# A change to a kernel

A Trainium2 kernel in Tile for eight cores. Each change is traced through the code before it is run; then its result is given, and at the end why.

## The inputs

From the reference program:

~~~python
D_MODEL = 1024
BATCH = 1
SEQ = 2048
DEPTH = 1
CHUNK = 64
N_META = 16
N_MIXERS = 3
POOL_WINDOWS = (2, 4, 8, 16)
N_POOL_GROUPS = len(POOL_WINDOWS)
POOL_GROUP = D_MODEL // N_POOL_GROUPS
N_HEADS = 8
HEAD_DIM = D_MODEL // N_HEADS
KV_LATENT = D_MODEL // 4
IDX_HEADS = 8
IDX_DIM = 64
TOPK_MAX = 256
Q_BLOCK = 128
CONV_WIDTH = 3
D_FF = -(-8 * D_MODEL // (3 * 256)) * 256
B_PROJ = D_MODEL + KV_LATENT + IDX_HEADS * IDX_DIM + IDX_DIM + IDX_HEADS
ALPHA = (2.0 * DEPTH) ** 0.25
BETA = (8.0 * DEPTH) ** -0.25
LN_EPS = 1e-5
kernel_name = "hybrid_pool_dsa_shortconv_deepnorm_trunk"
_drawn_inputs = setup_float32
def setup_float32(seed: int = 0) -> dict:
    key = jax.random.key(0)
    ks = iter(jax.random.split(key, 32))
    n_a, n_b, n_c = _n_of_kind(0), _n_of_kind(1), _n_of_kind(2)
    def nrm(shape, scale):
        return jax.random.normal(next(ks), shape, jnp.float32) * scale
    def near_one(shape):
        return 1.0 + nrm(shape, 0.02)
    d = D_MODEL
    return {
        "x": nrm((BATCH, SEQ, d), 1.0),
        "meta": nrm((N_META, d), 1.0),
        "a_w_in": nrm((n_a, d, d), d ** -0.5),
        "a_w_group": nrm((n_a, N_POOL_GROUPS, POOL_GROUP, POOL_GROUP), POOL_GROUP ** -0.5),
        "a_scale": near_one((n_a, d)),
        "a_w_out": nrm((n_a, d, d), BETA * d ** -0.5),
        "b_w_in": nrm((n_b, d, B_PROJ), d ** -0.5),
        "b_w_uk": nrm((n_b, N_HEADS, HEAD_DIM, KV_LATENT), HEAD_DIM ** -0.5),
        "b_w_uv": nrm((n_b, N_HEADS, KV_LATENT, HEAD_DIM), KV_LATENT ** -0.5),
        "b_w_out": nrm((n_b, d, d), BETA * d ** -0.5),
        "c_w_in": nrm((n_c, d, 3 * d), d ** -0.5),
        "c_conv": nrm((n_c, CONV_WIDTH, d), CONV_WIDTH ** -0.5),
        "c_w_out": nrm((n_c, d, d), BETA * d ** -0.5),
        "ln_mix_g": near_one((DEPTH, d)),
        "ln_mix_b": nrm((DEPTH, d), 0.02),
        "ffn_w_gu": nrm((DEPTH, d, 2 * D_FF), d ** -0.5),
        "ffn_w_down": nrm((DEPTH, D_FF, d), BETA * D_FF ** -0.5),
        "ln_ffn_g": near_one((DEPTH, d)),
        "ln_ffn_b": nrm((DEPTH, d), 0.02),
    }
def setup_float32(seed=0):
    import zlib
    import numpy as np
    out = dict(_drawn_inputs(seed))
    spreads = {}
    factors = {'meta': 8.0, 'a_scale': 6.832, 'ln_mix_b': 2.743, 'ln_ffn_g': 2.882, 'ln_ffn_b': 2.903}
    for name, (base, spread) in spreads.items():
        noise = np.random.default_rng([zlib.crc32(name.encode()), seed]).standard_normal(out[name].shape)
        drawn = base * np.exp(spread * noise) if base else spread * noise
        out[name] = __import__('jax').numpy.asarray(drawn.astype(out[name].dtype))
    for name, factor in factors.items():
        out[name] = (out[name] * factor).astype(out[name].dtype)
    return out
def setup_inputs():
    return {k: jnp.asarray(v).astype(jnp.bfloat16) for k, v in setup_float32(0).items()}
~~~

## The kernel

This version passes the check below.

~~~python
import concourse.bass as bass
from concourse import mybir
from concourse.libnrt import PhysicalAddress, get_fabric, logical_to_physical_core_id
from concourse.masks import make_identity
F32 = mybir.dt.float32
BF16 = mybir.dt.bfloat16
ACT = mybir.ActivationFunctionType
ALU = mybir.AluOpType
ACTE = mybir.EngineType.Activation
DVE = mybir.EngineType.DVE
PE = mybir.EngineType.PE
POOL = mybir.EngineType.Pool
SP = mybir.EngineType.SP
D = 1024
FF = 2816
NJ = FF // 128
TOK = 256
HALO = 16
W = HALO + TOK
ALPHA = 2.0 ** 0.25
EPS = 1e-5 / ALPHA**2
WINDOWS = (2, 4, 8, 16)
GROUP_ORDER = (3, 2, 1, 0)
JBLOCKS = tuple((j, j + 2) for j in range(0, NJ, 2))
SPLIT_J = 8
CH = 32
NCH = TOK // CH
QC = D // 4
FOLDED = 4
SPLIT = 64
EVERY = tuple(range(8))
ARRIVALS = (
    ((0, 1), EVERY),
    ((2, 3), EVERY),
    ((4,), EVERY),
    ((5,), EVERY),
    ((6,), (0, 1, 2, 3, 4, 5, 6)),
    ((6,), (7,)),
    ((7,), (1, 2)),
    ((7,), (3, 4, 5, 6)),
    ((7,), (7,)),
)
def input_shard_spec():
    return {}
class Peers:
    def __init__(self, arm):
        self.me = arm.logical % 8
        first = arm.logical - self.me
        self.pa = [
            PhysicalAddress.from_phys(logical_to_physical_core_id(first + r, arm.node_id_4), node_id=arm.node_id_4)
            for r in range(8)
        ]
    def mask(self, src, dst):
        a, b = self.pa[src], self.pa[dst]
        return get_fabric().get_dma_mask(a.rid, int(a.se_id), b.rid, int(b.se_id))
    def send(self, cc, dst, pieces, sem):
        to = self.pa[dst]
        cc.remote_dma_fused(
            [
                bass.RemoteDMATransfer(
                    dma_engine_mask=self.mask(self.me, dst),
                    pieces=[
                        ([bass.Src(i)], [bass.Dst(o, rid=to.rid, pnc=to.pnc, write_sem=sem.sem)]) for i, o in pieces
                    ],
                )
            ]
        )
    def gathered(self, ranks):
        return sum(self.mask(r, 0).bit_count() for r in ranks)
def kernel(tc, ins, outs):
    nc = tc.nc
    out = outs[0][0]
    x, meta = ins["x"][0], ins["meta"]
    w_in, w_grp, w_out = ins["a_w_in"][0], ins["a_w_group"][0], ins["a_w_out"][0]
    w_gu, w_dn = ins["ffn_w_gu"][0], ins["ffn_w_down"][0]
    with (
        tc.sbuf_pool(name="keep", bufs=1) as keep,
        tc.psum_pool(name="psA", bufs=4) as psA,
        tc.psum_pool(name="psD", bufs=4) as psD,
        tc.manual_schedule(engines={PE, ACTE, DVE, SP, POOL}),
    ):
        gu = keep.tile([128, 8, 2, FF], BF16, name="gu")
        recv = [
            [keep.tile([128, 2 * D if (c, b) == (NCH - 1, 0) else D], BF16, name=f"recv{c}_{b}") for b in range(2)]
            for c in range(NCH)
        ]
        h1T = keep.tile([128, 8, TOK], BF16, name="h1T")
        ident = keep.tile([128, 128], BF16, name="ident")
        pair = keep.tile([128, CH], F32, name="pair")
        mask = keep.tile([128, 4, 6], F32, name="mask")
        cols = keep.tile([128, 24], F32, name="cols")
        res = keep.tile([128, NCH - 1, QC], BF16, name="res")
        g1q = keep.tile([128, QC], BF16, name="g1q")
        b1q = keep.tile([128, QC], BF16, name="b1q")
        scratch = tc.dram_tile([TOK, D], BF16, name="scratch")
        g2q = keep.tile([128, QC], BF16, name="g2q")
        b2q = keep.tile([128, QC], BF16, name="b2q")
        half_neg = keep.tile([128, 1], F32, name="half_neg")
        eps = keep.tile([128, 1], F32, name="eps")
        n1 = keep.tile([128, 2, D], BF16, name="n1")
        warm = n1[:, 0, 0:128]
        sc, lncol = cols[:, 0:8], cols[:, 8:24]
        nc.vector.memset(warm, 0.0)
        nc.vector.memset(half_neg[:], -0.5)
        nc.vector.memset(eps[:], EPS)
        def warm_up(n):
            for _ in range(n):
                ps = psA.tile([128, 512], F32, name="pa")
                nc.tensor.matmul(ps[:].rearrange("p (r c) -> p r c", r=4), warm, warm.unsqueeze(1).broadcast_to([128, 4, 128]), start=True, stop=True)
        with (
            tc.sbuf_pool(name="stats", bufs=3) as stats,
            tc.collective(replica_groups=[list(range(8))], shared_outs=[r[:] for rs in recv for r in rs], sems=len(ARRIVALS)) as cc,
        ):
            with tc.sbuf_pool(name="mix", bufs=1) as mix:
                xn = mix.tile([128, 2, D], BF16, name="xn")
                hal = mix.tile([128, 128], BF16, name="hal")
                win = mix.tile([128, 8, D], BF16, name="win")
                wg = mix.tile([128, 4, 2, 256], BF16, name="wg")
                wo = mix.tile([128, 8, D], BF16, name="wo")
                xT = mix.tile([128, 8, W], BF16, name="xT")
                vT = mix.tile([128, 8, TOK], BF16, name="vT")
                yT = mix.tile([128, 8, TOK], BF16, name="yT")
                vecs = mix.tile([128, 128], BF16, name="vecs")
                ones = mix.tile([128, 1], BF16, name="ones")
                def load_win(engine, g, k):
                    c = slice(256 * g, 256 * g + 256)
                    engine.dma_start(
                        win[:, k, c], w_in[128 * k.start : 128 * k.stop, c].rearrange("(k p) c -> p k c", p=128)
                    )
                dummy = stats.tile([128, 1], F32, name="dummy")
                nc.scalar.activation(dummy[:], half_neg[:], ACT.Silu)
                for arm in tc.SwitchCoreId([SP]):
                    first = TOK * (arm.logical % 8)
                    own = x[first : first + TOK, :].rearrange("(t p) c -> p t c", t=2)
                    nc.sync.dma_start(xn[:, :, 0:512], own[:, :, 0:512])
                    halo = x[first - HALO : first, :] if first else meta[:, :]
                    nc.sync.dma_start(hal[:], halo.rearrange("t (d c) -> (t d) c", d=8))
                    load_win(nc.sync, GROUP_ORDER[0], slice(0, 4))
                    nc.sync.dma_start(xn[:, :, 512:1024], own[:, :, 512:1024])
                load_win(nc.sync, GROUP_ORDER[0], slice(4, 8))
                make_identity(nc, ident[:])
                nc.gpsimd.memset(vecs[:], 0.0)
                for g in GROUP_ORDER[1:]:
                    load_win(nc.sync, g, slice(0, 4))
                    load_win(nc.sync, g, slice(4, 8))
                nc.sync.dma_start(wg[:], w_grp.rearrange("g (k p) e -> p g k e", p=128))
                for i, v in enumerate((ins["a_scale"][0], ins["ln_mix_g"][0], ins["ln_mix_b"][0])):
                    nc.gpsimd.dma_start(vecs[8 * i : 8 * i + 8, :], v.rearrange("(k p) -> k p", p=128))
                for k, c in (
                    (slice(4, 8), slice(0, 512)),
                    (slice(0, 4), slice(0, 512)),
                    (slice(4, 8), slice(512, 768)),
                    (slice(0, 4), slice(512, 768)),
                    (slice(4, 8), slice(768, 1024)),
                    (slice(0, 4), slice(768, 1024)),
                ):
                    nc.sync.dma_start(
                        wo[:, k, c], w_out[128 * k.start : 128 * k.stop, c].rearrange("(k p) c -> p k c", p=128)
                    )
                for a, b in JBLOCKS:
                    for s in range(2):
                        nc.sync.dma_start(
                            gu[:, :, s, 128 * a : 128 * b],
                            w_gu[:, FF * s + 128 * a : FF * s + 128 * b].rearrange("(k p) c -> p k c", p=128),
                        )
                nc.vector.memset(ones[:], 1.0)
                def x_transposed(ds):
                    for d in ds:
                        ps = psA.tile([128, 512], F32, name="pa")
                        for t in range(2):
                            nc.tensor.matmul(
                                ps[:, 128 * t : 128 * t + 128],
                                xn[:, t, 128 * d : 128 * d + 128],
                                ident[:],
                                start=True,
                                stop=True,
                            )
                        if d % 2:
                            nc.vector.tensor_copy(xT[:, d, HALO:W], ps[:, 0:TOK])
                        else:
                            nc.scalar.copy(xT[:, d, HALO:W], ps[:, 0:TOK])
                warm_up(5)
                x_transposed(range(0, 1))
                ps = psD.tile([128, 512], F32, name="d")
                nc.tensor.matmul(ps[:, 0:128], hal[:], ident[:], start=True, stop=True)
                nc.vector.tensor_copy(xT[:, :, 0:HALO], ps[:, 0:128].rearrange("p (t d) -> p d t", d=8))
                x_transposed(range(1, 4))
                with tc.sbuf_pool(name="pool_tmp", bufs=2) as tmp:
                    def sheet(name, g, bufs=2):
                        flat = tmp.tile([128, 2 * W], F32, name=name, bufs=bufs)
                        flat = flat[:, 0 : 2 * (WINDOWS[g] + TOK)]
                        return flat, flat.rearrange("p (c t) -> p c t", c=2)
                    def project(g):
                        w = WINDOWS[g]
                        flat, u = sheet("u", g, 4)
                        first = g == GROUP_ORDER[0]
                        ups = [(psD if first else psA).tile([128, 512], F32, name="d" if first else "pa") for c in range(2)]
                        for lo, hi in ((0, 4), (4, 8)) if g in GROUP_ORDER[:2] else ((0, 8),):
                            for c, ps in enumerate(ups):
                                m = 2 * g + c
                                for k in range(lo, hi):
                                    nc.tensor.matmul(
                                        ps[:, 0 : w + TOK],
                                        win[:, k, 128 * m : 128 * m + 128],
                                        xT[:, k, HALO - w : W],
                                        start=k == 0,
                                        stop=k == 7,
                                    )
                                if hi == 8:
                                    nc.scalar.copy(u[:, c, :], ps[:, 0 : w + TOK])
                                elif first and c == 0:
                                    x_transposed(range(4, 8))
                        return flat, u
                    def summed(g, fu, between=None):
                        w = WINDOWS[g]
                        flat, u = fu
                        fa, a = sheet("a", g)
                        fb, b = sheet("b", g)
                        if w == 4:
                            nc.vector.tensor_tensor(a[:, :, 2 : w + TOK], u[:, :, 2 : w + TOK], u[:, :, 1 : w + TOK - 1], ALU.add)
                            between()
                            nc.vector.tensor_tensor(b[:, :, w : w + TOK], a[:, :, w : w + TOK], a[:, :, w - 2 : w + TOK - 2], ALU.add)
                        else:
                            nc.vector.tensor_tensor_scan(fa, ones[:].broadcast_to([128, 2 * (w + TOK)]), flat, 0.0, ALU.mult, ALU.add)
                            nc.gpsimd.tensor_tensor(b[:, :, w : w + TOK], a[:, :, w : w + TOK], a[:, :, 0:TOK], ALU.subtract)
                        return b
                    def pooled(g, fu, b):
                        w = WINDOWS[g]
                        nc.vector.scalar_tensor_tensor(
                            vT[:, 2 * g : 2 * g + 2, :],
                            b[:, :, w : w + TOK],
                            1.0 / w,
                            fu[1][:, :, w : w + TOK],
                            ALU.mult,
                            ALU.subtract,
                        )
                    def group(g):
                        for e in range(2):
                            m = 2 * g + e
                            ps = psA.tile([128, 512], F32, name="pa")
                            for k in range(2):
                                nc.tensor.matmul(
                                    ps[:, 0:TOK],
                                    wg[:, g, k, 128 * e : 128 * e + 128],
                                    vT[:, 2 * g + k, :],
                                    start=k == 0,
                                    stop=k == 1,
                                )
                            if m == 1:
                                nc.vector.tensor_scalar(yT[:, m, :], ps[:, 0:TOK], sc[:, m : m + 1], None, ALU.mult)
                            else:
                                nc.scalar.mul(yT[:, m, :], ps[:, 0:TOK], sc[:, m : m + 1])
                    korder = [2 * g + c for g in GROUP_ORDER for c in range(2)]
                    st1 = [stats.tile([128, 18 - 6 * t], F32, name=f"st1_{t}") for t in range(2)]
                    zs = [[(psD.tile([128, 512], F32, name="d"), 512 * h, 512) for h in range(2)] for t in range(2)]
                    zs[0][1:] = [
                        (zs[0][1][0], 512, 256),
                        (psA.tile([128, 512], F32, name="pa"), 768, 256),
                    ]
                    def mixed(t, h, lo, hi):
                        z, at, n = zs[t][h]
                        for i in range(lo, hi):
                            k = korder[i]
                            nc.tensor.matmul(
                                z[:, 0:n],
                                yT[:, k, 128 * t : 128 * t + 128],
                                wo[:, k, at : at + n],
                                start=i == 0,
                                stop=i == 7,
                            )
                    def measured(t, h):
                        z, at, n = zs[t][h]
                        nc.vector.tensor_tensor(z[:, 0:n], z[:, 0:n], xn[:, t, at : at + n], ALU.add)
                        nc.vector.bn_stats(st1[t][:, 6 * h : 6 * h + 6], z[:, 0:n])
                    u3 = project(3)
                    b3 = summed(3, u3)
                    u2 = project(2)
                    b2 = summed(2, u2)
                    pooled(3, u3, b3)
                    u1 = project(1)
                    ps = psA.tile([128, 512], F32, name="pa")
                    nc.tensor.matmul(ps[:, 0:24], vecs[:], ident[:, 0:24], start=True, stop=True)
                    nc.vector.tensor_scalar(sc[:, 0:2], ps[:, 0:2], 0.5 / ALPHA, None, ALU.mult)
                    nc.vector.tensor_scalar(sc[:, 2:8], ps[:, 2:8], 1.0 / ALPHA, None, ALU.mult)
                    nc.vector.tensor_copy(lncol, ps[:, 8:24])
                    b1 = summed(1, u1, lambda: pooled(2, u2, b2))
                    pooled(1, u1, b1)
                    u0 = project(0)[1]
                    nc.vector.tensor_tensor(vT[:, 0:2, :], u0[:, :, 1 : TOK + 1], u0[:, :, 2 : TOK + 2], ALU.subtract)
                    group(3)
                    group(2)
                    mixed(0, 0, 0, 1)
                    group(1)
                    mixed(0, 0, 1, 2)
                    mixed(0, 0, 2, 4)
                    group(0)
                    mixed(0, 0, 4, 8)
                    measured(0, 0)
                    mixed(0, 1, 0, 8)
                    measured(0, 1)
                    mixed(0, 2, 0, 8)
                    measured(0, 2)
                def deviation(t):
                    mv = stats.tile([128, 2], F32, name="mv")
                    nc.vector.bn_aggr(mv[:], st1[t][:])
                    ve = stats.tile([128, 1], F32, name="ve")
                    rstd = stats.tile([128, 1], F32, name="rstd")
                    nc.vector.tensor_scalar(ve[:], mv[:, 1:2], EPS, None, ALU.add)
                    nc.gpsimd.tensor_tensor(rstd[:], ve[:], half_neg[:], ALU.pow)
                    return mv[:, 0:1], rstd
                def normed(t, mu, rstd):
                    nb = stats.tile([128, 1], F32, name="nb")
                    nc.vector.scalar_tensor_tensor(nb[:], mu, -1.0, rstd[:], ALU.mult, ALU.mult)
                    for z, at, n in zs[t]:
                        o = n1[:, t, at : at + n]
                        if at == 0:
                            nc.scalar.activation(o, z[:, 0:n], ACT.Identity, bias=nb[:], scale=rstd[:])
                        else:
                            nc.vector.tensor_scalar(o, z[:, 0:n], mu, rstd[:], ALU.subtract, ALU.mult)
                def half(cols, t):
                    return cols.rearrange("p (c i) -> p i c", c=NCH)[:, 16 * t : 16 * t + 16, :]
                def transposed(t):
                    places = {}
                    for ds in ((4, 5, 6), (0, 1, 2, 3), (7,)):
                        ps = psD.tile([128, 512], F32, name="d") if t else psA.tile([128, 512], F32, name="pa")
                        for i, d in enumerate(ds):
                            places[d] = ps[:, 128 * i : 128 * i + 128]
                    for d in (4, 5, 0, 1, 2, 3, 6, 7):
                        nc.tensor.matmul(
                            places[d], n1[:, t, 128 * d : 128 * d + 128], ident[:], start=True, stop=True
                        )
                    for d in (4, 0, 5, 1, 6, 2, 3, 7):
                        o = half(h1T[:, d, :], t)
                        src = places[d].rearrange("p (i c) -> p i c", c=NCH)
                        g, b = lncol[:, d : d + 1], lncol[:, 8 + d : 9 + d]
                        if d in (4, 5, 6):
                            nc.vector.tensor_scalar(o, src, g, b, ALU.mult, ALU.add)
                        else:
                            nc.scalar.activation(o, src, ACT.Identity, bias=b, scale=g)
                normed(0, *deviation(0))
                mixed(1, 0, 0, 8)
                mixed(1, 1, 0, 4)
                transposed(0)
                measured(1, 0)
                mixed(1, 1, 4, 8)
                measured(1, 1)
                stats_b = deviation(1)
            with (
                tc.sbuf_pool(name="ffn", bufs=1, reuse_waits="tile") as ffn,
                tc.sbuf_pool(name="ffn2", bufs=3, reuse_waits="tile") as ffn2,
            ):
                aT = ffn.tile([128, NJ, TOK], BF16, name="aT")
                wd = ffn.tile([128, NJ, D], BF16, name="wd")
                for a, b in JBLOCKS[:-3] + tuple((j, j + 1) for j in range(NJ - 6, NJ)):
                    nc.sync.dma_start(
                        wd[:, a:b, :], w_dn[128 * a : 128 * b, :].rearrange("(k p) c -> p k c", p=128)
                    )
                def gate_up(j, t=None):
                    n = TOK if t is None else 128
                    def take(cols):
                        if t is None:
                            return cols
                        return cols.rearrange("p (c i) -> p c i", c=NCH)[:, :, 16 * t : 16 * t + 16]
                    ps = psA.tile([128, 512], F32, name="pa")
                    half_sums = [ps[:, 0:n], ps[:, n : 2 * n]]
                    order = [(s, k) for s in range(2) for k in range(8)]
                    if t is not None and j == 0:
                        half_sums[1] = psD.tile([128, 512], F32, name="d")[:, 0:n]
                        order = [(s, k) for k in (0, 1, 4, 2, 5, 3, 6, 7) for s in range(2)]
                    for s, k in order:
                        nc.tensor.matmul(
                            half_sums[s],
                            gu[:, k, s, 128 * j : 128 * j + 128],
                            take(h1T[:, k, :]),
                            start=k == 0,
                            stop=k == 7,
                        )
                    sg = ffn2.tile([128, TOK], F32, name="sg")
                    gate, up, act = sg[:, 0:n], half_sums[1], take(aT[:, j, :])
                    nc.scalar.activation(gate, ps[:, 0:n], ACT.Silu)
                    if t is not None:
                        gate, up = (a.rearrange("p (c i) -> p c i", c=NCH) for a in (gate, up))
                    nc.vector.scalar_tensor_tensor(act, up, 1.0 / ALPHA, gate, ALU.mult, ALU.mult)
                for j in range(SPLIT_J):
                    if j == 2:
                        normed(1, *stats_b)
                    if j == SPLIT_J - 3:
                        transposed(1)
                    gate_up(j, 0)
                def quartered(*pairs):
                    for quarter, v in pairs:
                        for q in range(4):
                            nc.gpsimd.dma_start(
                                quarter[CH * q : CH * q + CH, :], v[0:1, QC * q : QC * q + QC].broadcast_to([CH, QC])
                            )
                nc.gpsimd.dma_start(scratch.rearrange("(t p) d -> p t d", t=2), n1[:])
                quartered((g1q, ins["ln_mix_g"]), (b1q, ins["ln_mix_b"]))
                for q in range(4):
                    nc.gpsimd.dma_start(
                        res[CH * q : CH * q + CH, :, :],
                        scratch.rearrange("(i c) (q d) -> q i c d", c=NCH, q=4)[q, :, 0 : NCH - 1, :],
                    )
                quartered((g2q, ins["ln_ffn_g"]), (b2q, ins["ln_ffn_b"]))
                for c in range(NCH - 1):
                    hg = ffn2.tile([128, QC], F32, name="hg")
                    nc.gpsimd.tensor_tensor(hg[:], res[:, c, :], g1q[:], ALU.mult)
                    nc.gpsimd.tensor_tensor(res[:, c, :], hg[:], b1q[:], ALU.add)
                for j in range(SPLIT_J):
                    gate_up(j, 1)
                for j in range(SPLIT_J, NJ):
                    gate_up(j)
                nc.vector.memset(mask[:], 0.0)
                for b in range(4):
                    nc.vector.memset(mask[CH * b : CH * b + CH, b, :], 1.0)
                for b in range(1, 4):
                    nc.vector.tensor_tensor(
                        pair[:], pair[:] if b > 1 else ident[:, 0:CH], ident[:, CH * b : CH * b + CH], ALU.add
                    )
                nc.scalar.activation(dummy[:], eps[:], ACT.Sqrt)
                rows = out.rearrange("(r i c) d -> c (r i) d", c=NCH, i=CH)
                zc = [None] * NCH
                def down(c, lo, hi):
                    tok = slice(CH * c, CH * c + CH)
                    if lo == 0:
                        zc[c] = psD.tile([128, 512], F32, name="d")
                    z = zc[c]
                    for k in range(lo, hi):
                        for q in range(4):
                            nc.tensor.matmul(
                                z[CH * q : CH * q + CH, 0:QC],
                                aT[:, k, tok],
                                wd[:, k, QC * q : QC * q + QC],
                                start=k == 0,
                                stop=k == NJ - 1,
                            )
                def residual(c):
                    for i in range(2):
                        for q in range(4):
                            nc.tensor.matmul(
                                zc[c][CH * q : CH * q + CH, 128 * i : 128 * i + 128],
                                h1T[:, 2 * q + i, CH * c : CH * c + CH],
                                ident[:],
                                start=False,
                                stop=False,
                            )
                sts, mr, n2 = [None] * NCH, [None] * NCH, [None] * NCH
                def folded(c, st):
                    for b in range(1, 4):
                        nc.gpsimd.tensor_copy(st[0:CH, b, :], st[CH * b : CH * b + CH, 0, :])
                    mr[c] = stats.tile([128, 2], F32, name="mr")
                    std = stats.tile([128, 1], F32, name="std")
                    yield
                    nc.vector.bn_aggr(mr[c][0:CH, :], st[0:CH].rearrange("p b s -> p (b s)"))
                    nc.scalar.activation(std[0:CH, :], mr[c][0:CH, 1:2], ACT.Sqrt, bias=eps[0:CH, :])
                    nc.vector.reciprocal(mr[c][0:CH, 1:2], std[0:CH, :])
                    for b in range(1, 4):
                        nc.gpsimd.tensor_copy(mr[c][CH * b : CH * b + CH, :], mr[c][0:CH, :])
                    yield
                def spread(c):
                    st = stats.tile([128, 4, 6], F32, name="st")
                    nc.vector.bn_stats(st[:, 0, :], zc[c][:, 0:QC])
                    if c <= FOLDED:
                        sts[c] = folded(c, st)
                        next(sts[c])
                    else:
                        sts[c] = stats.tile([128, 4, 6], F32, name="stq")
                        nc.vector.tensor_tensor(sts[c][:], mask[:], st[:, 0:1, :].broadcast_to([128, 4, 6]), ALU.mult)
                def measured2(c):
                    nc.vector.tensor_tensor(zc[c][:, 0:QC], zc[c][:, 0:QC], res[:, c, :], ALU.add)
                    spread(c)
                def centered(c, mu):
                    n2[c] = ffn2.tile([128, QC], F32, name="n2")
                    nc.vector.scalar_tensor_tensor(n2[c][:], zc[c][:, 0:QC], mu, g2q[:], ALU.subtract, ALU.mult)
                def finish(c):
                    if c <= FOLDED:
                        next(sts[c])
                        return
                    ps = psA.tile([128, 512], F32, name="pa")
                    for q in range(4):
                        nc.tensor.matmul(
                            ps[CH * q : CH * q + CH, 0:24],
                            pair[:],
                            sts[c][:].rearrange("p b s -> p (b s)"),
                            start=True,
                            stop=True,
                        )
                    mr[c] = stats.tile([128, 2], F32, name="mr")
                    std = stats.tile([128, 1], F32, name="std")
                    nc.vector.bn_aggr(mr[c][:], ps[:, 0:24])
                    nc.scalar.activation(std[:], mr[c][:, 1:2], ACT.Sqrt, bias=eps[:])
                    centered(c, mr[c][:, 0:1])
                    nc.vector.reciprocal(mr[c][:, 1:2], std[:])
                    emit(c)
                def landing(c, r):
                    if c < NCH - 1:
                        return recv[c][r // 4][CH * (r % 4) : CH * (r % 4) + CH, :]
                    if r in (3, 4, 5, 6):
                        return recv[c][1][CH * (r - 3) : CH * (r - 2), :]
                    return recv[c][0][0:CH, D * (r - 1) : D * r] if r in (1, 2) else recv[c][0][CH : 2 * CH, 0:D]
                def stores(c, ranks):
                    if c == NCH - 1:
                        dst = rows[c, CH * ranks[0] : CH * (ranks[-1] + 1), :]
                        if ranks == (1, 2):
                            src = recv[c][0][0:CH, :].rearrange("i (r d) -> i r d", r=2)
                            return [(dst.rearrange("(r i) d -> i r d", i=CH), src)]
                        return [(dst, recv[c][1][:] if ranks == (3, 4, 5, 6) else landing(c, 7))]
                    pairs = []
                    for h in range(2):
                        rs = [r for r in ranks if r // 4 == h]
                        if rs:
                            at, n = CH * (rs[0] % 4), CH * len(rs)
                            pairs.append((rows[c, CH * rs[0] : CH * rs[0] + n, :], recv[c][h][at : at + n, :]))
                    return pairs
                def emit(c):
                    if c <= FOLDED:
                        centered(c, mr[c][:, 0:1])
                    rstd = mr[c][:, 1:2]
                    last = c == NCH - 1
                    parts = ((0, SPLIT), (SPLIT, QC)) if last else ((0, QC),)
                    mine = ffn2.tile([128, QC], BF16, name="mine")
                    for lo, hi in parts:
                        nc.vector.scalar_tensor_tensor(
                            mine[:, lo:hi], n2[c][:, lo:hi], rstd, b2q[:, lo:hi], ALU.mult, ALU.add
                        )
                    for arm in tc.SwitchCoreId([POOL, SP]):
                        p = Peers(arm)
                        slot = landing(c, p.me)
                        if p.me or not last:
                            (sem,) = (cc.sems[i] for i, (cs, ranks) in enumerate(ARRIVALS) if c in cs and p.me in ranks)
                            for lo, hi in parts:
                                pieces = [
                                    (mine[CH * q : CH * q + CH, lo:hi], slot[:, QC * q + lo : QC * q + hi])
                                    for q in range(4)
                                ]
                                p.send(cc, 0, pieces, sem)
                            if p.me:
                                continue
                        else:
                            nc.gpsimd.dma_start(rows[c, 0:CH, :].rearrange("i (q d) -> q i d", q=4), mine[:])
                        for i, (cs, ranks) in enumerate(ARRIVALS):
                            if cs[-1] != c:
                                continue
                            blocks = [blk for b in cs for blk in stores(b, ranks)]
                            cc.wait_inc(
                                cc.sems[i], len(cs) * len(parts) * p.gathered(ranks), acquire=[src for _, src in blocks]
                            )
                            for dst, src in blocks:
                                nc.sync.dma_start(dst, src)
                down(0, 0, 20)
                down(1, 0, 8)
                down(0, 20, NJ)
                measured2(0)
                for c in range(1, NCH - 1):
                    lo, mid = 8 if c == 1 else 0, max(12, 20 - c)
                    down(c, lo, mid)
                    finish(c - 1)
                    down(c, mid, NJ)
                    measured2(c)
                    if c - 1 <= FOLDED:
                        emit(c - 1)
                c = NCH - 1
                down(c, 0, 12)
                residual(c)
                finish(c - 1)
                down(c, 12, NJ)
                spread(c)
                finish(c)
~~~

## The check

Each version is built for the chip and then run in the instruction-level simulator with its race detector on. The run must end, and the outputs must be finite and agree with the reference within bounds. A version can fail by a data race, a semaphore race, a deadlock, NaN or inf, wrong values, a read of memory that it has not written, or a refusal by the build. The simulator fills memory that was never written with NaN and refuses most reads of bytes that still belong to an earlier tile. Tile gives a tile its slot at its first write; tiles of one tag take their slots in the order in which the code first writes them, while other ready work may be reordered; a deadlock over slots is found when the kernel is built.

## Change 1, to the kernel above

~~~diff
--- before.py
+++ after.py
@@ -103,6 +103,8 @@
         nc.vector.memset(warm, 0.0)
         nc.vector.memset(half_neg[:], -0.5)
         nc.vector.memset(eps[:], EPS)
+        one = keep.tile([128, 1], F32, name="one")
+        nc.vector.memset(one[:], 1.0)
         def warm_up(n):
             for _ in range(n):
                 ps = psA.tile([128, 512], F32, name="pa")
@@ -489,7 +491,7 @@
                     nc.vector.bn_aggr(mr[c][:], ps[:, 0:24])
                     nc.scalar.activation(std[:], mr[c][:, 1:2], ACT.Sqrt, bias=eps[:])
                     centered(c, mr[c][:, 0:1])
-                    nc.vector.reciprocal(mr[c][:, 1:2], std[:])
+                    nc.gpsimd.tensor_tensor(mr[c][:, 1:2], one[:], std[:], ALU.divide)
                     emit(c)
                 def landing(c, r):
                     if c < NCH - 1:
~~~

### Trace

1. The hunks.
   - Hunk 1 adds `one = keep.tile([128, 1], F32, name="one")` and `nc.vector.memset(one[:], 1.0)`: a new tag in `keep` (bufs=1), SBUF, 4 data bytes per partition.
   - Hunk 2, in `finish`, replaces the DVE `reciprocal` by `nc.gpsimd.tensor_tensor(mr[c][:, 1:2], one[:], std[:], ALU.divide)`. It touches tags `mr` and `std` of `stats` (bufs=3). No PSUM bank or explicit semaphore is named.

2. Does `one` fit? Tiles are padded to 32 bytes per partition.
   - `keep` before: gu 90112, recv 15·2048+4096 = 34816, h1T 4096, ident 256, pair 128, mask 96, cols 96, res 3584, four quarter vectors 2048, half_neg and eps 64, n1 4096. Sum 139392.
   - `stats`: dummy 32, st1_0 96, st1_1 64, mv, ve, rstd, nb, mr, std 32 each, st 96, stq 96 = 576; times 3 = 1728.
   - `mix`: xn 4096, hal 256, win 16384, wg 4096, wo 16384, xT 4352, vT 4096, yT 4096, vecs 256, ones 32 = 54048.
   - `pool_tmp`: 2176·(4+2+2) = 17408.
   - Peak 139392+1728+54048+17408 = 212576. The later phase holds aT 11264, wd 45056 and ffn2 3·3584 = 10752, that is 67072, less than mix plus pool_tmp at 71456.
   - The Trainium skill's SBUF page gives 224 KiB minus 16 KiB scratch, about 208 KiB. With 32 more bytes the peak is 212608 of about 212,800, leaving about 200. Tight, but it fits by this sum.

3. Who writes `one` before it is read? `nc.vector.memset(one[:], 1.0)` covers all 128 partitions and the single column, beside the `eps` memset. The name differs from the `mix` tile `ones`, which stays the scan's operand, so nothing is shadowed. `keep` outlives `finish`. The DVE-to-Pool dependency is a tracked tile access.

4. Which trips reach the new line? `if c <= FOLDED: next(sts[c]); return` sends c = 0..4 away. So only c = 5, 6, 7 divide: `finish(5)` in loop trip c=6, `finish(6)` before the last half of `down(7, ...)`, and `finish(7)` at the end.

5. Are the operands legal on Pool? The inputs are `one` and `std`, the output a column of `mr`: all SBUF, fp32, [128, 1], start partition 0. The PSUM tile `ps` is read only by DVE's `bn_aggr`. The kernel's `deviation` already issues a Pool `tensor_tensor` with `ALU.pow` on three such columns. For `ALU.divide` on Pool, the Trainium skill does not say; no printed line forbids it, and this remains a small build risk.

6. Do operand order and rounding hold? in0 is `one`, in1 is `std`, so the result is 1/std, with std = sqrt(var + eps) > 0 because `bias=eps[:]`. The consumer `rstd = mr[c][:, 1:2]` multiplies as before. No zero divisor, and fp32 throughout.

7. Could the overwrite of `mr[:, 1:2]` race? DVE `bn_aggr` writes both columns, ACT's Sqrt reads column 1 and writes `std`, then Pool writes column 1. Pool reads `std`, so it must wait for that very ACT instruction, whose read is then finished and which itself followed `bn_aggr`. `centered` reads only column 0, which Pool does not write; if tracking is coarser, an extra wait follows `centered`, issued earlier on DVE. DVE's `mine` op reads column 1 after Pool: a cross-engine RAW that Tile covers. Closed.

8. Pool neighbours: consecutive Pool instructions are no barrier between Q7 cores. The divide works lane by lane on bytes produced by DVE and ACT, so no Q7 core reads another core's preceding output. Its consumer is DVE.

9. Can Pool's order form a cycle? Trip c=6, Pool: the send of `emit(4)` from trip 5, then divide(5), then the send of `emit(5)`. Divide(5) needs ACT's `std`, which needs `bn_aggr` and PE's `pair` matmuls; `centered(5)` precedes `emit` on DVE. None waits for the later send. On rank 0 the final chunk's Pool `dma_start` follows divide(7) and needs `mine`, likewise downstream. The stores are on `nc.sync`. Peers' sends do not read anything rank 0 returns, so even an arrival wait on Pool would be met.

10. Slots: `std` and `mr` for c = 5, 6, 7 reuse those of c = 2, 3, 4, whose readers are in `finish` and `emit` calls issued before each new first write: `emit(4)` is in trip 5, and `finish(7)` is last. No later tile waits on the new Pool reader. Closed.

11. No fault was found. The riskiest new access is Pool's in-place write of `mr[c][:, 1:2]`, closed by its read of `std[:]` from the Sqrt that read that column. Residual risks are Pool's divide support and the margin of about 200 bytes. The forecast is a pass.

Verdict before the run: it passes the check (chance of passing: 86 in 100).

### Result

The version was refused by the build.

~~~text
AssertionError: tensor_tensor on nc.gpsimd: divide with in0 dt.float32, in1 dt.float32 and out dt.float32 has no Pool-engine datapath: with a floating-point out the Pool engine runs only pow, or add, subtract and mult on floating-point inputs (neuron-cc: NCC_IBIR766 "the Pool engine only supports pow/add/subtract/mult for float TensorTensor", or NCC_IXCG966 / NCC_IXCG083 when in0 is a 32- or 64-bit integer); use nc.vector.tensor_tensor
~~~

## Trying a fix

The message refuses a `tensor_tensor` on `nc.gpsimd`: `divide` with float32 in0, in1 and out has no Pool datapath; with a floating-point out, Pool runs only pow, add, subtract and mult. The line is the one added in `finish`, with `one`, `std` and `mr[c][:, 1:2]`, all `F32`. Step 5 left this as a small build risk and did not settle it. The other Pool `tensor_tensor` lines use subtract, pow, mult and add, so none shares the slip. A repair has to supply 1/std by an allowed operation. Raising `std` to the power -1 does so and keeps the reciprocal on Pool, whereas the message's suggestion of `nc.vector` would undo the move. The added constant therefore becomes -1.0 and serves as the exponent in in1.

~~~diff
--- before.py
+++ after.py
@@ -104,6 +104,6 @@
         nc.vector.memset(half_neg[:], -0.5)
         nc.vector.memset(eps[:], EPS)
-        one = keep.tile([128, 1], F32, name="one")
-        nc.vector.memset(one[:], 1.0)
+        neg_one = keep.tile([128, 1], F32, name="neg_one")
+        nc.vector.memset(neg_one[:], -1.0)
         def warm_up(n):
             for _ in range(n):
@@ -492,5 +492,5 @@
                     nc.scalar.activation(std[:], mr[c][:, 1:2], ACT.Sqrt, bias=eps[:])
                     centered(c, mr[c][:, 0:1])
-                    nc.gpsimd.tensor_tensor(mr[c][:, 1:2], one[:], std[:], ALU.divide)
+                    nc.gpsimd.tensor_tensor(mr[c][:, 1:2], std[:], neg_one[:], ALU.pow)
                     emit(c)
                 def landing(c, r):
~~~

The new line has the form that `deviation` already uses: base in in0, exponent column in in1, `ALU.pow`, all fp32 in SBUF. `std` is positive, so the result is 1/std. Tile count and sizes are unchanged, leaving the traced margin of about 200 bytes. The order of accesses is that of the divide. The remaining risk is a space or dependency fault hidden by the refusal, and it is small. Chance of passing: 93 in 100.

The patched version passed the check.

The run confirms that the build accepts `ALU.pow` here and that the outputs stay within the check's bounds; it was not run on a chip. The patch cures the fault: the refused operation is gone and the reciprocal stays on Pool, with no added order. It gives up only the literal divide, replaced by a power of -1. The run does not measure how closely that power matches a true reciprocal. Another place to mend is the constant: `half_neg` could serve on a variance with `eps` added, as in `deviation`.

## Why change 1 failed

The deciding rule comes from the build's own assertion: for a floating-point output, support on Pool depends on the ALU operation and the dtypes, not on `tensor_tensor` alone. Chunks 5, 6 and 7 reach the line, since `if c <= FOLDED:` returns earlier for 0 to 4. Before the change, `nc.vector.reciprocal` did this work on DVE, so no Pool divide was ever built. Space, slots and ordering play no part.

On a chip. The build refuses this version, so no program exists and nothing reaches a chip.

The trace in hindsight. Step 5 went wrong. It asked the right question about `ALU.divide` but closed on "no printed line forbids it". It set beside that the `ALU.pow` of `deviation`, which proves only pow; one supported operation says little of another. The printed code held a hint, not the rule: the Pool `tensor_tensor` lines use only subtract, mult, add and pow, and `deviation` obtains its reciprocal root through pow with `half_neg`. The list of allowed operations appears in the message. Step 11 then kept divide support as a residual risk but still forecast a pass.

The same hint led to the patched version, which takes the pow form with an exponent of -1. Steps 2, 3 and 10, on space, the constant's first write and the slots, hold and have no bearing on the refusal.

To carry over. When a change moves an elementwise operation to the Pool engine, check the exact ALU operation with its dtypes: a float `tensor_tensor` there takes only pow, add, subtract or mult, so a working pow does not license a divide.
